# A change to a kernel

A Trainium2 kernel in raw Bass. Each change is traced through the code before it is run; then its result is given, and at the end why.

## The inputs

From the reference program:

~~~python
D_MODEL = 1024
BATCH = 1
SEQ = 256
DEPTH = 1
GLA_HEADS = 4
GLA_DK = 64
GLA_DV = 128
GLA_GATE_RANK = 16
GLA_GATE_TEMP = 16.0
GLA_CHUNK = 64
SWA_HEADS = 8
SWA_KV_HEADS = 2
SWA_HEAD_DIM = 64
SWA_WINDOW = 128
SWA_BLOCK = 128
PEER_HEADS = 8
PEER_N_KEYS = 128
PEER_N_EXPERTS = PEER_N_KEYS * PEER_N_KEYS
PEER_QUERY_DIM = 256
PEER_TOPK = 16
PEER_TOKEN_BLOCK = 128
RMS_EPS = 1e-6
GLA_QK_WIDTH = GLA_HEADS * GLA_DK
GLA_WIDTH = GLA_HEADS * GLA_DV
SWA_WIDTH = SWA_HEADS * SWA_HEAD_DIM
SWA_KV_WIDTH = SWA_KV_HEADS * SWA_HEAD_DIM
MIX_WIDTH = GLA_WIDTH + SWA_WIDTH
IN_WIDTH = 2 * GLA_QK_WIDTH + GLA_WIDTH + GLA_GATE_RANK + GLA_WIDTH + SWA_WIDTH + 2 * SWA_KV_WIDTH
DEPTH_2 = 2
N_HEADS = 8
HEAD_DIM = D_MODEL // N_HEADS
Q_LORA = 256
KV_LORA = 128
IDX_HEADS = 8
IDX_DIM = 64
IDX_TOPK_MAX = 256
N_KV_GROUPS = 2
HEADS_PER_GROUP = N_HEADS // N_KV_GROUPS
CMP_LEN = 32
CMP_STRIDE = 16
CMP_HID = 256
SLC_BLK = 64
N_SLC_MAX = 16
WIN = 512
D_FF = 4 * D_MODEL
Q_BLK = 128
def setup_inputs(seed=0):
    out = dict(first_inputs(seed))
    for name, value in second_inputs(seed + 1).items():
        if name != "x":
            out[name + "_2"] = value
    return out
def setup_inputs(seed=0):
    import zlib
    import numpy as np
    out = dict(_drawn_inputs(seed))
    spreads = {}
    factors = {'norm2_g': 3.291,
     'b_gla_alpha': 2.944,
     'gla_norm_g': 3.818,
     'swa_norm_g': 3.269,
     'g_attn_2': 2.708,
     'g_mlp_2': 15.709,
     'a_g_q_lat_2': 3.11,
     'a_g_kv_lat_2': 8.0,
     'a_g_k_idx_2': 3.164,
     'g_kv_shared_2': 200.0,
     'cmp_pos_k_2': 28.37,
     'g_final_2': 175.449,
     'cmp_pos_v_2': 64.0}
    for name, (base, spread) in spreads.items():
        noise = np.random.default_rng([zlib.crc32(name.encode()), seed]).standard_normal(out[name].shape)
        drawn = base * np.exp(spread * noise) if base else spread * noise
        out[name] = __import__('jax').numpy.asarray(drawn.astype(out[name].dtype))
    for name, factor in factors.items():
        out[name] = (out[name] * factor).astype(out[name].dtype)
    return out
~~~

## The kernel

This version passes the check below. Parts that the changes do not touch are left out, as marked.

~~~python
from contextlib import ExitStack
import concourse.bass as bass
from concourse import mybir
ALU = mybir.AluOpType
ACT = mybir.ActivationFunctionType
F32 = mybir.dt.float32
BF16 = mybir.dt.bfloat16
F32R = mybir.dt.float32r
U32 = mybir.dt.uint32
I32 = mybir.dt.int32
AX = mybir.AxisListType.X
P = 128
T = 256
TT = T // P
D = 1024
C = D // P
# ... lines 17 to 19 left out
GH, GK, GV, CHUNK, SUB = 4, 64, 128, 64, 16
NCHUNK = T // CHUNK
NSUB = CHUNK // SUB
HP = GH * GK // P
# ... lines 24 to 27 left out
IH, IDIM, ITOP = 8, 64, 64
# ... lines 29 to 43 left out
ARING = 4
# ... lines 45 to 50 left out
    USE[_name] = _n
    _n += _k
SPLIT, _n = {}, 0
for _name, _k in _COUNTS:
    if _name in ("w_out", "peer_q", "peer_u", "peer_v", "a_o", "mlp0", "kv", "b_in", "b_o", "mlp1"):
        SPLIT[_name] = _n
        _n += _k
LOW, _n = {}, {"split_lo": 0, "split_lo_pool": 0}
for _name, _k in _COUNTS:
    if _name in SPLIT:
        _sem = "split_lo_pool" if _name in ("peer_q", "peer_u") else "split_lo"
        LOW[_name] = (_sem, _n[_sem])
        _n[_sem] += _k
XSPLIT = {n: i for i, n in enumerate(["w_out", "a_o", "b_in", "b_o"])}
RAW = {n: C * i for i, n in enumerate(["mlp0", "kv", "mlp1"])}
KV_TILES = (0, 1, 2, 3, 4, 5, 8, 9, 6, 7, 10, 11)
BODY = 8
_COLS = [("b_ada", 48), ("n1", 8), ("n2", 8), ("b_alpha", 2), ("gla_g", 4), ("swa_g", 4), ("fin", 8),
         ("attn", 16), ("mlp", 16), ("q_lat", 2), ("kv_lat", 1), ("k_idx", 1), ("kv_sh", 8), ("fin2", 8),
         ("pos_k", 32), ("pos_v", 32)]
COL, _n = {}, 0
for _name, _k in _COLS:
    COL[_name] = _n
    _n += _k
NCOL = _n
NORMS = ["n1", "gla", "swa", "n2", "fin", "attn0", "lat", "mlp0", "attn1", "mlp1", "fin2"]
NORM = {n: i + 1 for i, n in enumerate(NORMS)}
SQUARED = {n: i + 1 for i, n in enumerate(n for n in NORMS if n not in ("mlp0", "attn1", "mlp1"))}
def attention_units():
    units = [("swa", tt, j + 4 * half, 0, True, True) for tt in range(TT) for j in range(4) for half in range(2)]
    units += [("dsa", tt, h, 0, True, True) for tt in range(TT) for h in range(NH)]
    units += [("nsa", tt, h, b, b == 0, b == 1) for tt in range(TT) for h in range(NH) for b in range(2)]
    return units
UNITS = attention_units()
SPAN = {k: (min(i for i, u in enumerate(UNITS) if u[0] == k), 1 + max(i for i, u in enumerate(UNITS) if u[0] == k))
        for k in ("swa", "dsa", "nsa")}
OUTNO = []
for _u in UNITS:
    OUTNO.append((OUTNO[-1] if OUTNO else -1) + (1 if _u[4] else 0))
SEMS = """c_loaded x_loaded cols_loaded small_loaded xn_ready h_scaled h_chunks h2_sq h2_sum h2_scaled h2_hi h2_lo consts_made casts_made c_silu ada_used chain_dve chain_act chain_pool slots_used evacs alr_psum
alr_copied z_psum squares sums roots normed la_parts ex_ready ex_done gla_ops kl_psum kl_copied gla_scores
gla_scores_masked state_psum states_ready intra_psum inter_psum intra_copied gla_o_ready gla_done att_scored
att_biased att_max att_exp att_normed att_transposed att_copied att_pv att_out peer_scored peer_copied
peer_read split_hi split_lo split_lo_pool x_hi x_split raw_hi raw_lo raw_sq sum_ready x_chunks slice_hi slice_lo act_hi gate_logits gates_exp lists_ready
lists_psum lists_copied ones_set onehots products combined weighted acc_copied turned acc_done x_ready widx_psum
widx_copied rel_psum rel_relu rel_added causal_done relb_spread row_psum row_copied row_stored bias_loaded
bias_ready q_copied qabs_copied ckv_psum ckv_copied act_tiles hs_ready windows_ready hid_gelu hid_psum
hid_copied hid_spread kc_copied vc_ready gate_psum gate_exp cmp_psum cmp_shifted cmp_exp cmp_ready cmp_t
cmp_t_copied out_ready out_stored""".split()
def build(nc, xT_d, c_d, cols_d, ada_d, weights_d, small_d, alpha_d, keys_d, relb_d, onehot_d, sinks_d, out_d):
    ctx = ExitStack()
    with ctx:
        place = {"next": -(-nc.sbuf_base // 64) * 64}
        def sb(name, shape, dt=F32, offset=None):
            size = {F32: 4, F32R: 4, BF16: 2}[dt]
            for k in shape[1:]:
                size *= k
            assert offset is not None or place["next"] + size <= nc.sbuf_usable_end
            if offset is None:
                offset = place["next"]
                place["next"] += -(-size // 64) * 64
            where[name] = offset
            return nc.alloc_sbuf_tensor_at(name, shape, dt, offset=offset)
# ... lines 114 to 119 stand in the diff
        ring_hi = sb("ring_hi", [P, 2, D], F32R)
        big = sb("big", [P, NKEY, T])
        XT = sb("XT", [P, C, T])
        Xh, Xl = sb("Xh", [P, C, T], F32R), sb("Xl", [P, C, T], F32R)
        scr = sb("scr", [P, 2 * D])
        sq = sb("sq", [P, C, T])
        R = sb("R", [P, 3 * T])
        tk = sb("tk", [P, 2304])
        ones = sb("ones", [P, P])
        ident = sb("ident", [P, P])
        iota = sb("iota", [P, P])
        zeros = sb("zeros", [P, T], BF16)
        cols = sb("cols", [P, NCOL])
        mod = sb("mod", [P, 48])
        gain = sb("gain", [P, 2 * C])
        eps = sb("eps", [P, 1])
        stats = sb("stats", [P, 16])
        sinks = sb("sinks", [P, SH])
        bigf = big[:, :, :].rearrange("p a b -> p (a b)")
        at = {"front": 0, "back": 0}
        def area(part, *dims):
            n = 1
            for d in dims:
                n *= d
            v = bigf[:, at[part]:at[part] + n]
            at[part] += -(-n // 16) * 16
            assert at[part] <= NKEY * T
            if len(dims) == 2:
                v = v.rearrange("p (a b) -> p a b", b=dims[1])
            elif len(dims) == 3:
                v = v.rearrange("p (a b c) -> p a b c", b=dims[1], c=dims[2])
            elif len(dims) == 4:
                v = v.rearrange("p (a b c d) -> p a b c d", b=dims[1], c=dims[2], d=dims[3])
            return v
        vh = sb("vh", [P, 2, T], F32R, where["sq"])
        vl = sb("vl", [P, 2, T], F32R, where["sq"] + 2 * T * 4)
        X2h, X2l = sb("X2h", [P, C, T], F32R, where["scr"]), sb("X2l", [P, C, T], F32R, where["tk"])
        raw_x = {"mlp0": (X2h, X2l), "kv": (Xh, Xl), "mlp1": (X2h, X2l)}
        raw_gain = {"mlp0": ("mlp", 0), "kv": ("kv_sh", 0), "mlp1": ("mlp", C)}
        ssum = R[:, T:2 * T]
        def area_r(name, *dims):
            n = dims[0] * dims[1]
            offset = where["big"] + 4 * at["back"]
            at["back"] += n
            return sb(name, [P, *dims], F32R, offset)[:, :, :]
        HTf = area("front", C, T)
        keysT = area("front", 2 * P)
        brow = area("front", NH, BROW)
        early = brow.rearrange("p a b -> p (a b)")
        Rg, Psw = early[:, 0:D], early[:, D:D + 4 * 288].rearrange("p (a b) -> p a b", b=288)
        aring = area("front", ARING, D)
        cs = area("front", D)
        walr = area("front", C, 16)
        walpha = area("front", 256)
        alr = area("front", T)
        qg, kg = area("front", HP, T), area("front", HP, T)
        rs = area("front", GH, T)
        qs, ks = area("front", 4, T), area("front", T)
        vg, vs = area("front", TT, GH, P), area("front", TT, P)
        mid_lo = -(-at["front"] // T)
        zb, zab, zln, la = (area("front", HP, T) for _ in range(4))
        B = area("front", HP, T)
        eb, ebl = area("front", HP * NCHUNK), area("front", HP, T)
        qe, qp, kl = area("front", HP, T), area("front", HP, T), area("front", HP, T)
        eqp = area("front", HP, T)
        kp = area("front", NSUB, HP * T)
        klT = area("front", HP, TT, P)
        pm_sb = area("front", GH, TT, CHUNK)
        S3 = area("front", 3, HP, GV)
        mid_hi = at["front"] // T
        og = area("front", GH, T)
        os_ = area("front", 4, T)
        scanmask = area("front", T)
        ndist = area("front", T)
        mask64 = area("front", CHUNK)
        iota_i = area("front", T).bitcast(I32)
        iota_p = area("front", P).bitcast(I32)
        Ssw, PTsw = area("front", 4, 288), area("front", 2, T)
        relb = area("front", 8)
        oneh = area("front", BROW)
        relb_all = area("front", NH, P)
        Bt = area("back", NH, T)
        qT, oT = area("back", NH, T), area("back", NH, T)
        small = area("back", C, 32)
        cq, ckv, ki = area("back", 2, T), area("back", T), area("back", T)
        qi, qa = area("back", 4, T), area("back", NH, T)
        ckvT = area("back", TT, P)
        wi = area("back", TT, IH)
        rel = area("back", 4, T)
        score, work, selb = area("back", TT, T), area("back", TT, T), area("back", TT, T)
        top8 = area("back", TT, 8)
        KV = area("back", 12, T)
        HS = area("back", C, T)
        xk = area("back", 2, CL, 2 * NCMP)
        hid = area("back", 2, 2, 2 * NCMP)
        hgelu = area("back", 2, HID)
        hx = area("back", 2, NH, 16)
        kc = area("back", 2 * NCMP)
        vcz = area("back", NH, P)
        gates = area("back", TT, 24)
        cmask, cbias = area("back", TT, 16), area("back", TT, 16)
        blk = area("back", NH)
        cS, cP = area("back", TT * NH, 16), area("back", TT * NH, 16)
        cst = area("back", 4, TT * NH)
        pcT = area("back", TT, P)
        Sb, Pb, PTb = area("back", 4, 288), area("back", 4, 288), area("back", 2, T)
        relu_t, act_t = area("back", 4, T), area("back", 4, T)
        HTb = area("back", C, T)
        act_h, act_l = area_r("act_h", 4, T), area_r("act_l", 4, T)
        pacc = ctx.enter_context(nc.psum_tensor("pacc", [P, C, T], F32))
        paccf = pacc[:, :, :].rearrange("p a b -> p (a b)")
        pu = ctx.enter_context(nc.psum_tensor("pu", [P, 2, 512], F32))
        pm = ctx.enter_context(nc.psum_tensor("pm", [P, 512], F32))
        pn = ctx.enter_context(nc.psum_tensor("pn", [P, 512], F32))
        iota_ps = paccf[:, 3 * 512:3 * 512 + P]
        row_dram = nc.dram_tensor("bias_row", (NH, P, BROW), F32, kind="Internal").ap()
        def slot(n):
            return ring[:, n % RING, :]
        def column(name, i=0):
            return cols[:, COL[name] + i:COL[name] + i + 1]
        def strided(view, dims):
            a = view.ap
            return bass.AP(tensor=view.tensor, offset=view.offset, ap=[list(a[0])] + [list(d) for d in dims])
        def spread(keys):
            a = keys.ap
# ... lines 245 to 250 stand in the diff
            return pu[:, e % 2, 0:T]
        def slab_psum(k):
            return (paccf[:, 0:T], paccf[:, 1024:1024 + T])[k % 2] if k < GATED_FROM + GROUPS else (pm, pn)[k % 2][:, 0:T]
        def turned_acc(c):
            return (pu[:, 0, :], pu[:, 1, :], pm[:, :], pn[:, :])[c // 2][:, c % 2 * T:(c % 2 + 1) * T]
        def turned_psum(u):
            return paccf[:, (512, 1536)[u % 2]:(512, 1536)[u % 2] + T]
        def out_psum(w, rows):
            return paccf[rows, (1024, 0)[w % 2]:(1024, 0)[w % 2] + P]
        def keys_of(u):
            return P if UNITS[u][1] == 0 else T
        def tick(g, per_round, base):
            return base if g is None else g * per_round + base
        halves = (slice(0, 512), slice(512, D))
        def split_high(act, name, k, g=None):
            n = SLOT[name] + k
            act.wait_ge(slot_full[n % RING], tick(g, BODY // RING * 16, 16 * (n // RING + 1)))
            act.wait_ge(s["slots_used"], tick(g, BODY, n - 1))
            for half in halves:
                nc.scalar.activation(ring_hi[:, n % 2, half], ring[:, n % RING, half], ACT.Copy).then_inc(s["split_hi"], 1)
        def split_low(eng, api, name, k, g=None):
            n = SLOT[name] + k
            for j, half in enumerate(halves):
                eng.wait_ge(s["split_hi"], tick(g, 2 * BODY, 2 * (SPLIT[name] + k) + j + 1))
                api.tensor_tensor(ring_lo[:, n % RING, half], ring[:, n % RING, half],
                                  ring_hi[:, n % 2, half], ALU.subtract).then_inc(s[LOW[name][0]], 1)
        block = ctx.enter_context(nc.Block())
        @block.sync
        def _(sp):
            for dst, src, sem in ((cols[:, :], cols_d, "cols_loaded"), (relb[0:NB, :], relb_d, "small_loaded"),
                                  (oneh[0:NB, :], onehot_d, "small_loaded"), (walr, small_d[:, :, 0:16], "small_loaded"),
                                  (walpha[0:16, :], alpha_d, "small_loaded"), (keysT, keys_d, "small_loaded"),
                                  (sinks[:, :], sinks_d.partition_broadcast(P), "small_loaded")):
# ... lines 284 to 290 stand in the diff
                    sp.wait_ge(s["slots_used"], g * RING + (k + 1 - RING))
                    sp.dma_start(ring[:, k, :], weights_d[bass.ds(g * RING + k, 1), :, :].rearrange("a p n -> (a p) n"))\
                        .then_inc(slot_full[k], 16)
            sp.wait_ge(s["out_ready"], 1)
            sp.dma_start(out_d, sq[:, :, :].rearrange("p a b -> p (a b)")).then_inc(s["out_stored"], 16)
            sp.wait_ge(s["out_stored"], 16)
        @block.gpsimd
        def _(pool):
            n = [0]
            def step(ins):
# ... lines 301 to 313 stand in the diff
                                         pattern=[[-1, P]], channel_multiplier=1))
            for half in range(2):
                m = mask64[half * 64:half * 64 + 64, :]
                step(nc.gpsimd.affine_select(out=m, in_=m, compare_op=ALU.is_ge, fill=0.0, base=0, pattern=[[1, CHUNK]],
                                             channel_multiplier=-1))
            step(nc.gpsimd.iota(iota_p, pattern=[[1, P]], base=0, channel_multiplier=0))
            step(nc.gpsimd.iota(iota_i, pattern=[[1, T]], base=-P, channel_multiplier=-1))
            step(nc.gpsimd.tensor_copy(iota[:, :], iota_p))
            step(nc.gpsimd.tensor_copy(ndist, iota_i))
            step(nc.gpsimd.affine_select(out=ndist, in_=ndist, compare_op=ALU.is_ge, fill=NEG, base=P,
                                         pattern=[[-1, T]], channel_multiplier=1))
            nc.gpsimd.affine_select(out=ndist, in_=ndist, compare_op=ALU.is_ge, fill=NEG, base=-1,
                                    pattern=[[1, T]], channel_multiplier=-1).then_inc(s["consts_made"], 1)
            with pool.Fori(2 * C // ARING, MOD // ARING) as g:
                for k in range(ARING):
                    pool.wait_ge(s["ada_used"], g * ARING + (k + 1 - ARING))
                    pool.dma_start(aring[:, k, :], ada_d[bass.ds(g * ARING + k, 1), :, :].rearrange("a p n -> (a p) n"))\
                        .then_inc(ada_full[k], 16)
            pool.wait_ge(s["gla_done"], 1)
            for k in range(mid_lo, mid_hi, 4):
                step(nc.gpsimd.memset(big[:, k:min(k + 4, mid_hi), :], 1.0))
            pool.wait_ge(s["x_split"], 2 * XSPLIT["w_out"] + 2)
            step(nc.gpsimd.memset(big[:, GATED_FROM:mid_lo, :], 1.0))
            nc.gpsimd.memset(big[:, mid_hi:NKEY, :], 1.0).then_inc(s["ones_set"], 1)
            pool.wait_ge(s["h2_sq"], 2)
            h2sum = R[:, T:2 * T]
            step(nc.gpsimd.tensor_tensor(h2sum, sq[:, 0, :], sq[:, 1, :], ALU.add))
            for c in range(2, C - 1):
                pool.wait_ge(s["h2_sq"], c + 1)
                last = nc.gpsimd.tensor_tensor(h2sum, h2sum, sq[:, c, :], ALU.add)
                if c < C - 2:
                    step(last)
            last.then_inc(s["h2_sum"], 1)
            pool.wait_ge(s["slots_used"], SLOT["peer_q"])
            for i in range(2 * PH):
                split_low(pool, nc.gpsimd, "peer_q", i)
            with pool.Fori(0, NKEY // BODY) as g:
                for k in range(BODY):
                    split_low(pool, nc.gpsimd, "peer_u", k, g)
            pool.wait_ge(s["x_ready"], 2)
            pool.wait_ge(s["row_stored"], 16)
            for h in range(NH):
                src = bass.AP(tensor=row_dram.tensor, offset=h * P * BROW + P - 1, ap=[[BROW - 1, P], [1, T]])
                pool.dma_start(Bt[:, h, :], src).then_inc(s["bias_loaded"], 16)
            pool.dma_start(small, small_d[:, :, 16:48]).then_inc(s["bias_loaded"], 16)
            step(nc.gpsimd.memset(cmask, 1.0))
            step(nc.gpsimd.memset(blk, 1.0))
            step(nc.gpsimd.affine_select(out=cmask, in_=cmask, compare_op=ALU.is_ge, fill=0.0, base=1 - CL,
                                         pattern=[[P, TT], [-CS, 16]], channel_multiplier=1))
            step(nc.gpsimd.affine_select(out=blk, in_=blk, compare_op=ALU.is_ge, fill=0.0, base=0,
                                         pattern=[[-16, NH]], channel_multiplier=1))
            step(nc.gpsimd.affine_select(out=blk, in_=blk, compare_op=ALU.is_ge, fill=0.0, base=15,
                                         pattern=[[16, NH]], channel_multiplier=-1))
            pool.wait_ge(s["bias_loaded"], 16 * (NH + 1))
            nc.gpsimd.affine_select(out=Bt, in_=Bt, compare_op=ALU.is_ge, fill=NEG, base=P,
                                    pattern=[[0, NH], [-1, T]], channel_multiplier=1).then_inc(s["bias_ready"], 1)
            def add_squares(name):
                for c in range(1, C):
                    pool.wait_ge(s["raw_sq"], RAW[name] + c + 1)
                    last = nc.gpsimd.tensor_tensor(ssum, sq[:, 0, :] if c == 1 else ssum, sq[:, c, :], ALU.add)
                    if c < C - 1:
                        step(last)
                last.then_inc(s["sum_ready"], 1)
# ... lines 377 to 388 left out
        def _(pe):
# ... lines 390 to 420 left out
            def up_slot(name, k, e, g, per_round, x=None, xs=(Xh, Xl)):
# ... lines 422 to 455 left out
            def token_slot(name, k, xh, xl, g):
                n = SLOT[name] + k
                for half, w in enumerate(halves):
                    split_ready(name, k, half, g)
                    for tt in range(TT):
                        out = paccf[:, tt * D + half * 512:tt * D + (half + 1) * 512]
# ... lines 462 to 466 left out
            def turn_back(count):
                pe.wait_ge(s["acc_copied"], 2 * count)
                for c in range(C):
                    for tt in range(TT):
                        last = nc.tensor.transpose(turned_acc(c)[:, tt * P:(tt + 1) * P],
                                                   scr[:, tt * D + c * P:tt * D + (c + 1) * P], ident[:, :])
# ... lines 473 to 538 left out
            for h in range(GH):
                for c in range(NCHUNK):
                    for i in range(NSUB):
# ... lines 542 to 544 left out
                        last = mm((pm, pn)[h % 2][rows, col:col + SUB],
                                  kp[keys_at(h), i, (h // 2) * T + t0:(h // 2) * T + t0 + CHUNK],
# ... lines 547 to 554 left out
            for c in range(3):
                for h in range(GH):
                    rows = slice((c % 2) * 64, (c % 2) * 64 + 64)
                    base = 1024 + (c % 2) * 512 + (c // 2) * 256 + (h // 2) * GV
                    last = mm(paccf[keys_at(h), base:base + GV], klT[rows, h // 2, c // 2, keys_at(h)],
                              vg[rows, c // 2, h, :], start=True, stop=True)
            last.then_inc(s["state_psum"], 1)
            pe.wait_ge(s["gla_scores_masked"], 1)
            for h in range(GH):
                for c in range(NCHUNK):
                    rows = slice((c % 2) * 64, (c % 2) * 64 + 64)
                    base = (h * 2 + c // 2) * CHUNK
                    last = mm((pm, pn)[c % 2][:, base:base + CHUNK], vg[rows, c // 2, h, :],
# ... lines 568 to 600 left out
            def first_query():
                n, e = SLOT["peer_q"], USE["peer_q"]
                pe.wait_ge(s["evacs"], e - 1)
                for c in range(C):
# ... lines 605 to 607 left out
                    last = three(entry(e), n, slice(c * P, (c + 1) * P), Xh[:, c, :], Xl[:, c, :], c == 0, c == C - 1)
# ... lines 609 to 625 left out
            with pe.Fori(0, GATED_FROM // BODY) as g:
# ... lines 627 to 629 left out
            for tt in range(TT):
                for q in range(3):
                    bank = (pm, pn)[tt]
                    last = nc.tensor.transpose(bank[:, q * P:(q + 1) * P], tk[:, 1536 + (q * TT + tt) * P:
                                               1536 + (q * TT + tt + 1) * P], ident[:, :])
            last.then_inc(s["lists_psum"], 1)
            with pe.Fori(GATED_FROM // BODY, (GATED_FROM + GROUPS) // BODY) as g:
                for k in range(BODY):
# ... lines 638 to 640 left out
                    for i in range(4):
                        j = k % 4 * 4 + i
                        last = mm((pm, pn)[k % 2][:, i * P:(i + 1) * P], sq[:, j // 2, j % 2 * P:(j % 2 + 1) * P],
                                  scr[:, j * P:(j + 1) * P], start=True, stop=True)
                    last.then_inc(s["products"], 1)
            with pe.Fori((GATED_FROM + GROUPS) // BODY, NKEY // BODY) as g:
# ... lines 647 to 661 left out
            with pe.Fori(0, NKEY // BODY) as g:
# ... lines 663 to 730 left out
            def mlp(name):
# ... lines 732 to 742 left out
                with pe.Fori(1, FF // P // 4) as g:
# ... lines 744 to 816 left out
        def _(act):
# ... lines 818 to 826 left out
            def root(k, width=D):
                act.wait_ge(s["sums"], k)
                f(R[:, 0:T], pn[:, 0:T], ACT.Sqrt, scale=1.0 / width, bias=eps[:, 0:1]).then_inc(s["roots"], 1)
            def raw_high(name, c):
                col, at0 = raw_gain[name]
                f(raw_x[name][0][:, c, :], XT[:, c, :], ACT.Copy, scale=column(col, at0 + c)).then_inc(s["raw_hi"], 1)
            def raw_square(name, c):
                f(sq[:, c, :], XT[:, c, :], ACT.Square).then_inc(s["raw_sq"], 1)
            def x_high(x, j):
                f(Xh[:, 4 * j:4 * j + 4, :], x, ACT.Copy).then_inc(s["x_hi"], 1)
# ... lines 837 to 872 left out
            act.dma_start(cs, c_d.partition_broadcast(P)).then_inc(s["c_loaded"], 16)
# ... lines 874 to 876 left out
            f(cs, cs, ACT.Silu).then_inc(s["c_silu"], 1)
# ... lines 878 to 884 left out
            for c in range(C):
                act.wait_ge(s["h_scaled"], c + 1)
                f(HTf[:, c, :], HTf[:, c, :], ACT.Identity, bias=mod[:, 2 * c + 1:2 * c + 2],
                  scale=mod[:, 2 * c:2 * c + 1]).then_inc(s["h_chunks"], 1)
# ... lines 889 to 897 left out
            step(f(zab, zab, ACT.Exp, scale=-1.0))
            f(zln, zab, ACT.Ln, bias=ones[:, 0:1]).then_inc(s["la_parts"], 1)
            for i in range(18):
# ... lines 901 to 903 left out
                if i < 2:
                    evac(n_slot, qg[:, i, :], src, scale=float(GK) ** -0.5)
                elif i < 4:
                    evac(n_slot, kg[:, i - 2, :], src)
                elif i < 8:
                    evac(n_slot, rs[:, i - 4, :], src, func=ACT.Silu)
                elif i < 12:
                    evac(n_slot, qs[:, i - 8, :], src, scale=float(SD) ** -0.5)
                elif i == 12:
                    evac(n_slot, ks, src)
                elif i < 17:
                    evac(n_slot, vg[:, :, i - 13, :], src.rearrange("p (a b) -> p a b", a=TT))
# ... lines 916 to 919 left out
            f(zb, B, ACT.Exp, scale=inv)
            f(eqp, eqp, ACT.Exp, scale=inv)
            f(ebl, ebl, ACT.Exp, scale=inv)
            f(eb, strided(B[:, 0, CHUNK - 1:CHUNK], [[CHUNK, HP * NCHUNK]]), ACT.Exp, scale=inv)
            f(kp, kp, ACT.Exp, scale=inv).then_inc(s["ex_done"], 1)
# ... lines 925 to 935 left out
            f(Rg[:, 0:512], pm[:, :], ACT.Sqrt, scale=1.0 / GV, bias=eps[:, 0:1])
            f(Rg[:, 512:1024], pn[:, :], ACT.Sqrt, scale=1.0 / GV, bias=eps[:, 0:1]).then_inc(s["roots"], 1)
# ... lines 938 to 961 left out
            for c in range(C):
                act.wait_ge(s["h2_scaled"], c + 1)
                f(Xh[:, c, :], HTf[:, c, :], ACT.Identity, bias=mod[:, 24 + c:25 + c]).then_inc(s["h2_hi"], 1)
            def scores_copy(i):
# ... lines 966 to 968 left out
                f(scr[:, i % 4 * T:(i % 4 + 1) * T], paccf[:, i % 4 * 512:i % 4 * 512 + T], ACT.Copy)\
# ... lines 970 to 981 left out
            def expert_tile(k, g=None):
                act.wait_ge(s["slots_used"], tick(g, BODY, SLOT["peer_u"] + k + 1))
                dst = big[:, k, :] if g is None else big[:, bass.ds(g * BODY + k, 1), :]
# ... lines 985 to 989 left out
            def value_slice(k, g=None):
                src = big[:, k, :] if g is None else big[:, bass.ds(g * BODY + k, 1), :]
# ... lines 992 to 994 left out
            with act.Fori(0, GATED_FROM // BODY) as g:
# ... lines 996 to 999 left out
            f(tk[:, 1024:1280], tk[:, 1024:1280], ACT.Exp).then_inc(s["gates_exp"], 1)
# ... lines 1001 to 1006 left out
            with act.Fori(GATED_FROM // BODY, (GATED_FROM + GROUPS) // BODY) as g:
# ... lines 1008 to 1019 left out
            with act.Fori(0, NKEY // BODY - 1) as g:
# ... lines 1021 to 1027 left out
            f(scr[:, 0:D], paccf[:, 0:D], ACT.Copy).then_inc(s["acc_copied"], 1)
# ... lines 1029 to 1041 left out
            f(wi, pm[:, 0:TT * IH].rearrange("p (a b) -> p a b", a=TT), ACT.Copy,
              scale=float(IH) ** -0.5 * float(IDIM) ** -0.5).then_inc(s["widx_copied"], 1)
            act.wait_ge(s["sums"], NORM["lat"])
            f(R[:, 0:T], pn[:, 0:T], ACT.Sqrt, scale=1.0 / QL, bias=eps[:, 0:1])
            f(R[:, T:3 * T], pm[:, :], ACT.Sqrt, scale=1.0 / P, bias=eps[:, 0:1]).then_inc(s["roots"], 1)
# ... lines 1047 to 1057 left out
            f(qa, pacc[:, :, :], ACT.Copy, scale=float(HD) ** -0.5).then_inc(s["qabs_copied"], 1)
# ... lines 1059 to 1078 left out
            def mlp(name, x_no, tiles):
# ... lines 1080 to 1085 left out
                with act.Fori(0, FF // P // 4 - 1) as g:
# ... lines 1087 to 1119 left out
            for i in range(C):
                if i + 2 < C:
                    split_high(act, "b_in", i + 2)
                evac(SLOT["b_in"] + i, qT[:, i, :], entry(USE["b_in"] + i), scale=float(HD) ** -0.5)
            act.wait_ge(s["gate_psum"], 1)
            f(gates, pm[:, 0:TT * 24].rearrange("p (a b) -> p a b", a=TT), ACT.Exp, scale=-1.0).then_inc(s["gate_exp"], 1)
# ... lines 1126 to 1130 left out
            split_high(act, "b_o", 1)
            attend("nsa", lambda u: (slice(0, P), oT[:, UNITS[u][2], UNITS[u][1] * P:(UNITS[u][1] + 1) * P]))
            act.wait_ge(s["att_out"], OUTNO[SPAN["nsa"][1] - 1] + 1)
            both_high(oT)
            after_product("b_o", "mlp1")
            mlp("mlp1", 6, 32)
            act.wait_ge(s["x_ready"], 4)
            squares(XT[:, :, :], sq[:, :, :])
            root(NORM["fin2"])
        @block.vector
        def _(dve):
            v = nc.vector
            n = [0]
            def step(ins):
                n[0] += 1
                ins.then_inc(s["chain_dve"], 1)
                dve.wait_ge(s["chain_dve"], n[0])
            def x_low(name, x, j):
                dve.wait_ge(s["x_hi"], 2 * XSPLIT[name] + j + 1)
                v.tensor_tensor(Xl[:, 4 * j:4 * j + 4, :], x, Xh[:, 4 * j:4 * j + 4, :], ALU.subtract)\
                    .then_inc(s["x_split"], 1)
            def both_low(name, x):
                for j in range(2):
                    x_low(name, x[:, 4 * j:4 * j + 4, :], j)
            def scaled(dst, src, gains, k, width=T):
                dve.wait_ge(s["roots"], k)
                step(v.reciprocal(R[:, 0:T], R[:, 0:T]))
                for c in range(len(gains)):
                    last = v.scalar_tensor_tensor(dst[:, c, :], src[:, c, :], gains[c], R[:, 0:T], ALU.mult, ALU.mult)
                return last
            def attend(kind, bias, gate=None, filler=None):
                u0, u1 = SPAN[kind]
                Sx, Px = (Ssw, Psw) if kind == "swa" else (Sb, Pb)
                def logits(u):
                    L = keys_of(u)
                    dve.wait_ge(s["att_scored"], u + 1)
                    if u >= 4:
                        dve.wait_ge(s["att_exp"], u - 3)
                    bias(u, Sx[:, u % 4, 0:L], score_psum(u)[:, 0:L])
                    dve.wait_ge(s["att_biased"], u + 1)
                    wid = L + (1 if kind == "swa" else 0)
                    v.reduce_max(stats[:, u % 4:u % 4 + 1], Sx[:, u % 4, 0:wid], AX, negate=True)\
                        .then_inc(s["att_max"], 1)
                def normed(u):
                    dve.wait_ge(s["att_exp"], u + 1)
                    step(v.reciprocal(stats[:, 8 + u % 4:9 + u % 4], stats[:, 4 + u % 4:5 + u % 4]))
                    L = keys_of(u)
                    pr = Px[:, u % 4, 0:L]
                    if gate is None:
                        last = v.tensor_scalar(pr, pr, stats[:, 8 + u % 4:9 + u % 4], None, ALU.mult)
                    else:
                        last = v.tensor_scalar(pr, pr, stats[:, 8 + u % 4:9 + u % 4], gate(u), ALU.mult, ALU.mult)
                    last.then_inc(s["att_normed"], 1)
                for st in range(u0, u1 + 1):
                    if st < u1:
                        logits(st)
                    if u0 <= st - 1:
                        normed(st - 1)
                    if filler is not None:
                        filler(st - u0)
            v.memset(ones[:, :], 1.0)
            v.memset(zeros[:, :], 0.0)
            v.memset(scanmask, 1.0)
            step(v.memset(eps[:, :], EPS))
# ... lines 1195 to 1202 stand in the diff
            step(v.tensor_scalar(strided(first[:, 0:1], [[2, C]]), strided(first[:, 0:1], [[2, C]]), 1.0, None, ALU.add))
            dve.wait_ge(s["c_silu"], 1)
            modulation(0, 6)
            dve.wait_ge(s["small_loaded"], 16 * 6)
            v.tensor_copy(relb_all[0:NB, :, :], strided(relb[0:NB, 0:1], [[1, NH], [0, P]])).then_inc(s["relb_spread"], 1)
            dve.wait_ge(s["roots"], NORM["n1"])
            step(v.reciprocal(R[:, 0:T], R[:, 0:T]))
            for c in range(C):
                last = v.scalar_tensor_tensor(HTf[:, c, :], XT[:, c, :], column("n1", c), R[:, 0:T], ALU.mult, ALU.mult)
            last.then_inc(s["xn_ready"], 1)
            for c in range(3):
                dve.wait_ge(s["ada_used"], 6)
                v.tensor_tensor(mod[:, 2 * c:2 * c + 2], mod[:, 2 * c:2 * c + 2], first[:, 2 * c:2 * c + 2], ALU.add)\
                    .then_inc(s["h_scaled"], 1)
            for c in range(3, C):
                modulation(2 * c, 2)
                dve.wait_ge(s["ada_used"], 2 * c + 2)
                v.tensor_tensor(mod[:, 2 * c:2 * c + 2], mod[:, 2 * c:2 * c + 2], first[:, 2 * c:2 * c + 2], ALU.add)\
                    .then_inc(s["h_scaled"], 1)
            dve.wait_ge(s["h_chunks"], C)
            v.memset(stats[:, 0:1], 0.0).then_inc(s["normed"], 1)
            dve.wait_ge(s["la_parts"], 1)
            step(v.scalar_tensor_tensor(la, zb, 0.0, zln, ALU.min, ALU.subtract))
            for hp in range(HP):
                last = v.tensor_tensor_scan(B[:, hp, :], scanmask, la[:, hp, :], 0.0, ALU.mult, ALU.add)
            step(last)
            NS = HP * T // SUB
            Bf = B.rearrange("p a b -> p (a b)")
            mid = strided(Bf[:, SUB // 2:SUB // 2 + 1], [[SUB, NS], [0, SUB]])
            v.tensor_tensor(eqp.rearrange("p a b -> p (a b)").rearrange("p (a b) -> p a b", b=SUB),
                            Bf.rearrange("p (a b) -> p a b", b=SUB), mid, ALU.subtract)
            by_chunk = Bf.rearrange("p (a b) -> p a b", b=CHUNK)
            lastb = strided(Bf[:, CHUNK - 1:CHUNK], [[CHUNK, HP * NCHUNK], [0, CHUNK]])
            v.tensor_tensor(ebl.rearrange("p a b -> p (a b)").rearrange("p (a b) -> p a b", b=CHUNK),
                            lastb, by_chunk, ALU.subtract)
            for i in range(NSUB):
                o = i * SUB + SUB // 2
                ref = strided(Bf[:, o:o + 1], [[CHUNK, HP * NCHUNK], [0, CHUNK]])
                last = v.tensor_tensor(kp[:, i, :].rearrange("p (a b) -> p a b", b=CHUNK), ref, by_chunk, ALU.subtract)
            step(last)
            v.tensor_scalar(kp, kp, 80.0 * GATE_TEMP, None, ALU.min).then_inc(s["ex_ready"], 1)
            modulation(2 * C, 18)
            dve.wait_ge(s["ex_done"], 1)
            dve.wait_ge(s["evacs"], 18)
            v.tensor_tensor(qe, qg, zb, ALU.mult)
            v.tensor_tensor(qp, qg, eqp, ALU.mult)
            v.tensor_tensor(kl, kg, ebl, ALU.mult)
            kgf = kg.rearrange("p a b -> p (a b)")
            for i in range(NSUB):
                last = v.tensor_tensor(kp[:, i, :], kp[:, i, :], kgf, ALU.mult)
            last.then_inc(s["gla_ops"], 1)
            modulation(2 * C + 18, 6)
            dve.wait_ge(s["gla_scores"], 1)
            dve.wait_ge(s["consts_made"], 1)
            for par in range(2):
                dst = pm_sb.rearrange("p (a b) c d -> p a b c d", b=2)[:, :, par, :, :]
                m = strided(mask64, [[0, 2], [0, TT], [1, CHUNK]])
                last = v.tensor_tensor(dst, (pm, pn)[par][:, 0:T].rearrange("p (a c d) -> p a c d", a=2, c=TT), m,
                                       ALU.mult)
            last.then_inc(s["gla_scores_masked"], 1)
            dve.wait_ge(s["state_psum"], 1)
            def added(c):
                base = 1024 + (c % 2) * 512 + (c // 2) * 256
# ... lines 1266 to 1289 left out
            v.tensor_tensor(og, og, rs, ALU.mult).then_inc(s["gla_done"], 1)
# ... lines 1291 to 1300 left out
            dve.wait_ge(s["ada_used"], MOD)
# ... lines 1302 to 1346 left out
            def h2_low(c):
                dve.wait_ge(s["h2_hi"], c + 1)
                v.scalar_tensor_tensor(Xl[:, c, :], HTf[:, c, :], mod[:, 24 + c:25 + c], Xh[:, c, :], ALU.add, ALU.subtract)\
# ... lines 1350 to 1367 left out
            vv = tk[:, 0:512].rearrange("p (a b c d) -> p a b c d", a=TT, b=2, c=PH)
            iu = tk[:, 512:1024].bitcast(U32).rearrange("p (a b c d) -> p a b c d", a=TT, b=2, c=PH)
            gs = tk[:, 1024:1280].rearrange("p (a c d) -> p a c d", a=TT, c=PH)
            ci = tk[:, 1280:1536].bitcast(U32).rearrange("p (a c d) -> p a c d", a=TT, c=PH)
            lists = tk[:, 1536:2304].rearrange("p (q a c) -> p q a c", q=3, a=TT)
# ... lines 1373 to 1387 left out
            for i in range(2 * PH):
                h, half = i // 2, i % 2
                dve.wait_ge(s["peer_copied"], i + 1)
                best16([(scr[:, i % 4 * T + tt * P:i % 4 * T + (tt + 1) * P], vv[:, tt, half, h, :], iu[:, tt, half, h, :],
                         sqf[:, 1024 + tt * P:1024 + (tt + 1) * P]) for tt in range(TT)]).then_inc(s["peer_read"], 1)
                dve.wait_ge(s["peer_read"], i + 1)
            step(v.tensor_copy(tk[:, 512:1024], tk[:, 512:1024].bitcast(U32)))
            cand = scr[:, :]
            for tt in range(TT):
                a = strided(tk[:, tt * 256:tt * 256 + 1], [[16, PH], [1, 16], [0, 16]])
                b = strided(tk[:, tt * 256 + 128:tt * 256 + 129], [[16, PH], [0, 16], [1, 16]])
# ... lines 1399 to 1401 left out
            cif = tk[:, 1280:1536].bitcast(U32)
            step(v.tensor_scalar(tk[:, 0:256].bitcast(U32), cif, 4, None, ALU.logical_shift_right))
            step(v.tensor_scalar(tk[:, 256:512].bitcast(U32), cif, 15, None, ALU.bitwise_and))
            step(v.tensor_copy(tk[:, 0:512], tk[:, 0:512].bitcast(U32)))
            step(v.tensor_copy(iota_ps, iota[:, :]))
            for q in range(2):
                for tt in range(TT):
                    for h in range(0, PH, 4):
                        oh = paccf[:, 0:1024].rearrange("p (a b) -> p a b", b=16)
                        r0 = q * 256 + tt * P + h * 16
                        p_b = strided(tk[:, r0:r0 + 1], [[1, 64], [0, 16]])
# ... lines 1413 to 1415 left out
                        key = strided(tk[:, k0:k0 + 1], [[16, 4], [0, 16], [1, 16]])
# ... lines 1417 to 1419 left out
            g3 = tk[:, 1024:1280].rearrange("p (a b) -> p a b", b=16)
            mx = scr[:, 0:16]
            step(v.tensor_copy(mx, strided(tk[:, 1024:1025], [[16, TT * PH]])))
# ... lines 1423 to 1429 left out
            def listed(q, j, g, n=4):
                r0 = q * T + 4 * j
                return R[:, r0:r0 + n] if g is None else R[:, bass.ds(g * 4 * BODY + (r0 - 4 * GATED_FROM), n)]
# ... lines 1433 to 1435 left out
            def second_keys(j, g=None):
                for i in range(4):
                    last = v.tensor_scalar(scr[:, (j % 4 * 4 + i) * P:(j % 4 * 4 + i + 1) * P], iota_ps,
# ... lines 1439 to 1441 left out
            def combine(j, g=None):
                dve.wait_ge(s["products"], tick(g, BODY, j + 1 - (GATED_FROM if g is not None else 0)))
                w = big[:, :, j * 4:j * 4 + 4] if g is None else big[:, :, bass.ds(g * 4 * BODY + (4 * j - 4 * GATED_FROM), 4)]
# ... lines 1445 to 1447 left out
            def weigh(k, place, g=None):
                dve.wait_ge(s["evacs"], tick(g, BODY, USE["peer_u"] + k + 1))
                w = big[:, k, :] if g is None else big[:, bass.ds(g * BODY + k, 1), :].rearrange("p a b -> p (a b)")
                v.tensor_tensor(w, place, w, ALU.mult).then_inc(s["weighted"], 1)
            def slice_low(k, g=None):
                dve.wait_ge(s["slice_hi"], tick(g, BODY, k + 1))
                src = big[:, k, :] if g is None else big[:, bass.ds(g * BODY + k, 1), :].rearrange("p a b -> p (a b)")
# ... lines 1455 to 1462 left out
            with dve.Fori(GATED_FROM // BODY, (GATED_FROM + GROUPS) // BODY - 1) as g:
# ... lines 1464 to 1483 left out
            with dve.Fori(0, NKEY // BODY - 1) as g:
# ... lines 1485 to 1491 left out
            v.tensor_copy(scr[:, D:2 * D], paccf[:, D:2 * D]).then_inc(s["acc_copied"], 1)
# ... lines 1493 to 1548 left out
            def mlp_out(name, k):
# ... lines 1550 to 1562 left out
                with dve.Fori(0, n_slots // BODY - 1) as g:
# ... lines 1564 to 1666 left out
def kernel(**inputs):
# ... lines 1668 to 1671 left out
    def tiles(w):
        return w.reshape(C, P, -1, P).transpose(2, 1, 0, 3).reshape(-1, P, D)
    w_in = a["w_in"][0]
    cut = np.cumsum([256, 256, 512, 16, 512, 512, 128, 128])
    qg, kg, vg, alr, rg, qs, ks, vs = np.split(w_in, cut[:-1], axis=1)
    pair = np.array([[j, j + 4] for j in range(4)]).ravel()
    qs = qs.reshape(D, SH, SD)[:, pair].reshape(D, -1)
    w_out = a["w_out"][0]
    w_out = np.concatenate([w_out[:512], w_out[512:].reshape(SH, SD, D)[pair].reshape(512, D)])
    swa_g = a["swa_norm_g"][0].reshape(SH, SD)[pair].reshape(-1)
    u = a["peer_u"][0].reshape(NKEY, NKEY, C, P).transpose(1, 3, 2, 0).reshape(NKEY, P, D)
    v = a["peer_v"][0].reshape(NKEY, NKEY, D).transpose(1, 0, 2)
# ... lines 1684 to 1686 left out
    def rows2(w):
        return w.reshape(2, P, -1, 512).transpose(2, 1, 0, 3).reshape(-1, P, D)
    def mlp(l):
        up = tiles(a["w_up_2"][l]).reshape(-1, 4, P, D)
        down = a["w_down_2"][l].reshape(-1, 4, P, D)
        return np.concatenate([up, down], axis=1).reshape(-1, P, D)
    def w1(w):
        return w.reshape(8, 4, P, HID).transpose(0, 2, 1, 3).reshape(8, P, D)
# ... lines 1695 to 1697 left out
    weights = np.concatenate([
        tiles(np.concatenate([qg, kg, rg, qs, ks, vg, vs], axis=1)), tiles(w_out),
        tiles(a["w_peer_q"][0]), u, v, a_tiles, rows2(a["a_w_uq_2"][0].reshape(QL, -1)),
        rows2(a["a_w_q_idx_2"][0].reshape(QL, -1)), a["a_w_uk_2"][0].transpose(2, 1, 0).reshape(1, P, D),
        a["a_w_uv_2"][0].reshape(1, P, D), tiles(a["a_w_o_2"][0]), mlp(0), tiles(a["w_kv_shared_2"])[list(KV_TILES)],
        w1(a["cmp_w1_k_2"]), w1(a["cmp_w1_v_2"]), w2, tiles(b_in[:, :D]), tiles(a["b_w_o_2"][0]), mlp(1)])
    assert weights.shape == (NSLOT, P, D)
    small = np.concatenate([alr, a_in[:, 448:456], b_in[:, D:]], axis=1).reshape(C, P, 48).transpose(1, 0, 2)
# ... lines 1706 to 1719 left out
    bucket = np.where(dist < exact, dist, np.minimum(large, NB - 1))
    onehot = (bucket[None, :] == np.arange(NB)[:, None]).astype(np.float32)
    arrays = {
        "xT": a["x"][0].reshape(T, C, P).transpose(2, 1, 0),
        "c": a["c"][0], "cols": columns, "ada": a["w_ada"][0].T.reshape(MOD, P, D)[by_chunk],
# ... lines 1725 to 1734 left out
    return r.results[0]["outT"].reshape(P, C, T).transpose(2, 1, 0).reshape(1, T, D)
~~~

## The check

Each version is built for the chip and then run in the instruction-level simulator with its race detector on. The run must end, and the outputs must be finite and agree with the reference within bounds. A version can fail by a data race, a semaphore race, a deadlock, NaN or inf, wrong values, a read of memory that it has not written, or a refusal by the build. The simulator fills memory that was never written with NaN and refuses most reads of bytes that still belong to an earlier tile.

## Change 1, to the kernel above

~~~diff
--- before.py
+++ after.py
@@ -114,6 +114,7 @@
         where = {}
         s = {n: ctx.enter_context(nc.semaphore(n)) for n in SEMS}
         slot_full = [ctx.enter_context(nc.semaphore(f"slot_full{k}")) for k in range(RING)]
+        ada_first = [ctx.enter_context(nc.semaphore(f"ada_first{k}")) for k in range(2 * C)]
         ada_full = [ctx.enter_context(nc.semaphore(f"ada_full{k}")) for k in range(ARING)]
         ring = sb("ring", [P, RING, D])
         ring_lo = sb("ring_lo", [P, RING, D], F32R, where["ring"])
@@ -245,6 +246,14 @@
             return bass.AP(tensor=keys.tensor, offset=keys.offset, ap=[list(a[0]), [1, 4], [0, P]])
         def score_psum(u):
             return (pm[:, 0:T], pn[:, 0:T], pu[:, 0, 0:T], pu[:, 1, 0:T])[u % 4]
+        early_h = sb("early_h", [P, 2 * D], F32, where["Xh"])[:, :]
+        early_l = sb("early_l", [P, 2 * D], F32, where["Xl"])[:, :]
+        first_rows = [aring[:, k, :] for k in range(ARING)]
+        for wide in (scr, tk, early_h, early_l, kp.rearrange("p a b -> p (a b)")):
+            first_rows += [wide[:, k * D:(k + 1) * D] for k in range(2)]
+        first_rows += [rs.rearrange("p a b -> p (a b)"), vg.rearrange("p a b c -> p (a b c)")]
+        def mod_row(n):
+            return first_rows[n] if n < 2 * C else aring[:, n % ARING, :]
         def row_bank(h):
             return paccf[:, h % 2 * 512:(h % 2 + 1) * 512]
         def entry(e):
@@ -284,7 +293,7 @@
                 sp.dma_start(dst, src).then_inc(s[sem], 16)
             for k in range(RING):
                 if k < 2:
-                    sp.wait_ge(s["ada_used"], 2 * C - 4 + 2 * k)
+                    sp.wait_ge(s["ada_used"], 8 + 4 * k)
                 sp.dma_start(ring[:, k, :], weights_d[k, :, :]).then_inc(slot_full[k], 16)
             with sp.Fori(1, NSLOT // RING) as g:
                 for k in range(RING):
@@ -301,13 +310,8 @@
                 n[0] += 1
                 ins.then_inc(s["chain_pool"], 1)
                 pool.wait_ge(s["chain_pool"], n[0])
-            for k in range(ARING):
-                pool.dma_start(aring[:, k, :], ada_d[k, :, :]).then_inc(ada_full[k], 16)
-            with pool.Fori(1, 2 * C // ARING) as g:
-                for k in range(ARING):
-                    pool.wait_ge(s["ada_used"], g * ARING + (k + 1 - ARING))
-                    pool.dma_start(aring[:, k, :], ada_d[bass.ds(g * ARING + k, 1), :, :].rearrange("a p n -> (a p) n"))\
-                        .then_inc(ada_full[k], 16)
+            for n_row in range(2 * C):
+                pool.dma_start(mod_row(n_row), ada_d[n_row, :, :]).then_inc(ada_first[n_row], 16)
             step(nc.gpsimd.memset(ident[:, :], 0.0))
             step(nc.gpsimd.memset(mask64, 1.0))
             step(nc.gpsimd.affine_select(out=ident[:, :], in_=ident[:, :], compare_op=ALU.not_equal, fill=1.0, base=0,
@@ -1195,8 +1199,9 @@
             v.memset(strided(scanmask[:, 0:1], [[CHUNK, NCHUNK]]), 0.0).then_inc(s["casts_made"], 1)
             def modulation(first, count):
                 for n in range(first, first + count):
-                    dve.wait_ge(ada_full[n % ARING], 16 * (n // ARING + 1))
-                    v.tensor_tensor_reduce(out=aring[:, n % ARING, :], in0=aring[:, n % ARING, :], in1=cs, scale=1.0, scalar=0.0,
+                    dve.wait_ge(ada_first[n] if n < 2 * C else ada_full[n % ARING],
+                                16 if n < 2 * C else 16 * ((n - 2 * C) // ARING + 1))
+                    v.tensor_tensor_reduce(out=mod_row(n), in0=mod_row(n), in1=cs, scale=1.0, scalar=0.0,
                                            op0=ALU.mult, op1=ALU.add, accum_out=mod[:, n:n + 1]).then_inc(s["ada_used"], 1)
             dve.wait_ge(s["cols_loaded"], 16)
             first = cols[:, COL["b_ada"]:COL["b_ada"] + 2 * C]
~~~

### Trace

**Step 1. The hunks in order.**
- Hunk 1 adds sixteen semaphores `ada_first0..15`.
- Hunk 2 adds F32 views `early_h`, `early_l` over `Xh`, `Xl`. It also adds the list `first_rows` over `aring`, `scr`, `tk`, both views, `kp`, `rs` and `vg`, and the function `mod_row`.
- Hunk 3 changes the SP waits on `ada_used` before ring slots 0 and 1 from 12 and 14 to 8 and 12.
- Hunk 4 replaces the Pool loads of rows 0 to 15 (four direct, twelve in a Fori) with sixteen unguarded DMAs on `ada_first[n]`.
- Hunk 5 changes the wait and the operands in `modulation`.

**Step 2. Semaphore count.** `SEMS` holds 117 names. `ARING` adds 4 and the new list 16, making 137 plus `RING`. The value of `RING` is left out, but it would need to be above 100 to reach the 256 semaphores on the core, of which some are reserved. At 4 KiB per partition per slot, a ring of 100 slots would be 400 KiB, more than a partition holds. This likely closes.

**Step 3. Do the rows number sixteen, each 1024 floats?**
- Rows 0 to 3 are `aring[:, k, :]`.
- The loop over five `wide` buffers adds two each: rows 4, 5 in `scr`; 6, 7 in `tk`; 8, 9 in `early_h`; 10, 11 in `early_l`; 12, 13 in `kp`.
- `rs` is row 14 and `vg` row 15, so the list has 16 = `2 * C` entries.

Widths: `scr` has 2048 floats; `tk` has 2304, with slices ending at 2048. `Xh` has C × T = 2048 floats, as `early_h` has. `kp` is 4 × 512 = 2048; `rs` is 4 × 256 = 1024; `vg` is 2 × 4 × 128 = 1024. The rearrange strings match: `kp` and `rs` were made with two dims, `vg` with three. All areas are contiguous, so the flattening is legal. `where["Xh"]` and `where["Xl"]` are set before the new lines, and a given offset skips the space test. No bytes are added to SBUF.

**Step 4. Do two rows share bytes?** `scr`, `tk`, `Xh` and `Xl` are separate allocations. `aring`, `rs`, `vg` and `kp` are separate runs of `at["front"]`. `cs`, the other operand, is its own front area. `X2h` and `X2l` alias `scr` and `tk`, but they carry `mlp0` and `mlp1` data, far later. `vh` and `vl` lie on `sq`, which is not borrowed. No pair overlaps.

**Step 5. The first sixteen trips.** Pool issues rows 0 to 15 with no wait. Nothing has written those bytes earlier in the printed code, so the DMAs have no predecessor to race. Each row has its own semaphore, so completion order between DMAs does not matter. The Trainium skill's page "DMA: Bandwidth & Descriptors" warns that transfers in flight sharing one semaphore can fill each other's count. Here DVE waits 16 on `ada_first[n]`, which only row n increments. For n = 0, 9 and 15 the operand is `mod_row(n)`, the very destination of that DMA. The data has landed before the read.

**Step 6. The remaining Fori.** It runs g from 4 to 11. At g = 4, k = 0 Pool waits `ada_used` ≥ 16 + 0 + 1 − 4 = 13, then writes aring slot 0, last used by row 0. At g = 4, k = 3 it waits 16, and slot 3 was last used by row 3. At g = 5, k = 0 it waits 17, meaning row 16 is done. At g = 11, k = 3 it waits 44, and slot 3 was row 43, the 44th. `ada_used` is incremented by DVE in row order, so each count covers its slot.

The consumer count is `16 * ((n - 2 * C) // ARING + 1)`: row 16 waits 16, row 20 waits 32, row 47 waits 16 × 8 = 128. Each `ada_full[k]` receives eight increments of 16. Had the old `n // ARING + 1` remained, row 16 would wait for 80; the subtraction removes that. Row 20's DMA is issued only after `ada_used` ≥ 17, hence after DVE passed row 16's wait, so no two in-flight DMAs share a semaphore.

**Step 7. Can `rs`, `vg` or `kp` be overwritten before rows 12 to 15 are consumed?** ACT writes `rs` at i = 4 to 7 and `vg` at i = 13 to 16, from products of `w_in`. Those products contract all eight chunks of `HTf`. Chunk 7 is written by ACT after `act.wait_ge(s["h_scaled"], c + 1)` with value 8. DVE gives the eighth increment after `dve.wait_ge(s["ada_used"], 2 * c + 2)`, that is 16. In ACT's own stream the h_chunks loop precedes the evacuations, so all sixteen reductions are finished. `kp` is written by DVE after `dve.wait_ge(s["h_chunks"], C)`, which is later still. Pool's memset over `kp` waits for `gla_done`.

**Step 8. `Xh`, `Xl`, `scr` and `tk`.** The printed writers include `x_high`, `x_low`, the `h2_hi` group, `scores_copy`, the expert top-k code and `acc_copied`. All come after the gated attention and so after `ada_used` 16. ACT is ordered by `h_scaled` 8, DVE by its own wait on 16. Could ACT use one of them as scratch before the h_chunks loop? Its lines 818 to 826, 837 to 872 and 878 to 884 are partly left out. The visible norm path uses `sq`, `pn` and `R`, and the printed call is `squares(XT[:, :, :], sq[:, :, :])` for the last norm. Nothing printed puts early data in the borrowed buffers. PE has no SBUF writes.

The F32R readers of `Xh` come after ACT rewrites the part that they read through the F32R tensor, so the F32 view leaves nothing behind that they read.

**Step 9. The SP waits.** `ada_used` reaches 8 in the trip c = 3 and 12 in the trip c = 5. Do those trips need ring data? They follow `c_silu`, `small_loaded`, `cols_loaded` and `roots` for n1. The relevant SP loads are issued before the ring loop, and the n1 norm takes `XT`. No cycle forms. Is the wait protecting the ring's bytes? `ring` is the first allocation of its own and only `ring_lo` lies on it; modulation rows never sit there. The lower value alters pacing only, on the printed lines.

**Step 10. Neighbours on Pool.** The sixteen DMAs precede `step(nc.gpsimd.memset(ident...))`, and `n[0]` is untouched by DMAs, so `chain_pool` counts stay right. `consts_made` no longer waits behind `ada_used` counts, since the removed Fori held them. Could the constants now be written too early over something live? `ident`, `mask64`, `iota_i`, `ndist` and `iota` are their own areas, and DVE's `scanmask` is separate. Descriptor volume is small: 9 read and 9 write descriptors per engine per DMA by the same DMA page, so 144 of each for sixteen. At 16 bytes each over 16 engines that is about 72 KiB in all, spread over a carveout of 16 KiB per partition.

**Step 11. Operand legality.** `tensor_tensor_reduce` takes two F32 SBUF inputs starting at partition 0, with the same in-place form as before. The rows cover 128 × 1024 and `cs` is 1024 wide. `accum_out` still goes to `mod[:, n:n + 1]`, and values are unchanged. Rows 16 to 47 still use `aring`.

**Step 12. Weighing.** No certain fault was found. The riskiest access is the unguarded borrowing of `scr`, `tk`, `Xh` and `Xl`. It is closed for later use by the wait on `ada_used` of 16 before the eighth `h_scaled`, with a small residue in the unseen early ACT lines. The forecast is that this version should pass; a data race on a borrowed buffer would be the likeliest alternative.

Verdict before the run: it passes the check (chance of passing: 88 in 100).

### Result

The version passed the check. It also gave the right result on a Trainium2 chip.

## Why change 1 passed

A near version failed with a semaphore race:

~~~text
SemaphoreRace: DVE (I-7608) waits for semaphore $221 ada_first >= 16, which can be met by Pool (I-144) (incremented it to 16) and also by Pool (I-155) (incremented it to 192): on hardware the wait may pass after either.
~~~

From that version to this one:

~~~diff
--- before.py
+++ after.py
@@ -115,5 +115,5 @@
         s = {n: ctx.enter_context(nc.semaphore(n)) for n in SEMS}
         slot_full = [ctx.enter_context(nc.semaphore(f"slot_full{k}")) for k in range(RING)]
-        ada_first = ctx.enter_context(nc.semaphore("ada_first"))
+        ada_first = [ctx.enter_context(nc.semaphore(f"ada_first{k}")) for k in range(2 * C)]
         ada_full = [ctx.enter_context(nc.semaphore(f"ada_full{k}")) for k in range(ARING)]
         ring = sb("ring", [P, RING, D])
@@ -312,5 +312,5 @@
                 pool.wait_ge(s["chain_pool"], n[0])
             for n_row in range(2 * C):
-                pool.dma_start(mod_row(n_row), ada_d[n_row, :, :]).then_inc(ada_first, 16)
+                pool.dma_start(mod_row(n_row), ada_d[n_row, :, :]).then_inc(ada_first[n_row], 16)
             step(nc.gpsimd.memset(ident[:, :], 0.0))
             step(nc.gpsimd.memset(mask64, 1.0))
@@ -1200,6 +1200,6 @@
             def modulation(first, count):
                 for n in range(first, first + count):
-                    dve.wait_ge(ada_first if n < 2 * C else ada_full[n % ARING],
-                                16 * (n + 1) if n < 2 * C else 16 * ((n - 2 * C) // ARING + 1))
+                    dve.wait_ge(ada_first[n] if n < 2 * C else ada_full[n % ARING],
+                                16 if n < 2 * C else 16 * ((n - 2 * C) // ARING + 1))
                     v.tensor_tensor_reduce(out=mod_row(n), in0=mod_row(n), in1=cs, scale=1.0, scalar=0.0,
                                            op0=ALU.mult, op1=ALU.add, accum_out=mod[:, n:n + 1]).then_inc(s["ada_used"], 1)
~~~

The easiest place to break was the wait in front of row n's reduction. Sixteen Pool DMAs are issued with no wait between them, and a later one may land first. The line that holds is `dve.wait_ge(ada_first[n] if n < 2 * C else ...)` with threshold 16: `ada_first[n]` receives exactly one increment of 16, from the DMA that fills `mod_row(n)`.

The near version counted all sixteen rows on one `ada_first`, with thresholds `16 * (n + 1)`. The message shows the DVE wait for 16 met by Pool I-144, which raised it to 16, or by I-155, which raised it to 192 = 12 × 16. Likely these are the DMAs of rows 0 and 11, eleven ids apart, and the wait is row 0's. Row 0 could then be reduced before it had landed.

The rule comes from the DMA skill page: nothing orders DMAs across the engines, and in-flight transfers sharing a semaphore can fill each other's count. The message enforces the same. Rows 16 to 47 reuse `ada_full[k]` safely, because Pool's `ada_used` wait leaves one transfer in flight per semaphore. The near version on a chip: not run.

The trace in hindsight. Step 5 decided it: each row has its own semaphore, and the shared-count warning is applied to exactly the place where the near version failed. Step 6 closes the later rows; its values 13, 16, 17, 44, 80 and 128 recount correctly, as do 117 names and 137 semaphores in step 2. Step 8 rested on left-out ACT lines for early use of `scr`, `tk`, `Xh` and `Xl`, and step 2 on the unprinted `RING`. The passing run settles both for the checker, and the chip run gave the right result. Step 10's descriptor room was an estimate, with no failure seen.

To carry over. When several DMA loads are issued without waits between them, check that each consumer's wait counts every transfer that can raise its semaphore, except those ordered after the wait or after the transfers that it counts, since a shared running count can otherwise be met by later transfers.
